# A change to a kernel

A Trainium2 kernel in raw Bass. Each change is traced through the code before it is run; then its result is given, and at the end why.

## The inputs

From the reference program:

~~~python
D_MODEL = 1024
BATCH = 1
SEQ = 128
DEPTH = 2
DEC_BATCH = 1
DEC_SEQ = 128
PAST_LEN = 128
GRID_W = 64
N_EVEN = (DEPTH + 1) // 2
N_ODD = DEPTH // 2
MLA_HEADS = 8
QK_NOPE = 64
QK_ROPE = 32
QK_HEAD = QK_NOPE + QK_ROPE
V_HEAD = 64
Q_LORA = 256
KV_LORA = 128
ROPE_THETA = 10000.0
MLA_WIDTH = MLA_HEADS * V_HEAD
SC_GROUPS = 8
SC_WIDTH = D_MODEL // 2
SC_KERNEL = 3
IN0_WIDTH = Q_LORA + KV_LORA + QK_ROPE + 3 * SC_WIDTH
IN0_SPLITS = (Q_LORA, Q_LORA + KV_LORA, Q_LORA + KV_LORA + QK_ROPE,
              Q_LORA + KV_LORA + QK_ROPE + SC_WIDTH, Q_LORA + KV_LORA + QK_ROPE + 2 * SC_WIDTH)
CONF_KERNEL = 31
D_FF = 2816
N_EXPERTS = 8
TOP_K = 2
D_FF_EXPERT = 3584
Q_BLOCK = 128
EPS = 1e-6
kernel_name = "hybrid_mla_shortconv_conformer_moe_dit_step"
~~~

The reference program's inputs, by name, type and shape:

~~~text
x_prompt: float32 [1, 128, 1024]
x_sample: float32 [1, 128, 1024]
cache_ckv: float32 [1, 1, 128, 128]
cache_kpe: float32 [1, 1, 128, 32]
c: float32 [1, 1024]
c_ctx: float32 [1024]
ada_w: float32 [2, 1024, 6144]
ada_b: float32 [2, 6144]
norm_mix: float32 [2, 1024]
norm_ffn: float32 [2, 1024]
w_in: float32 [1, 1024, 1952]
q_a_norm: float32 [1, 256]
w_qb: float32 [1, 256, 768]
kv_a_norm: float32 [1, 128]
w_kvb: float32 [1, 128, 1024]
q_norm: float32 [1, 96]
k_norm: float32 [1, 96]
w_sc: float32 [1, 3, 512]
w_o: float32 [1, 1024, 1024]
ffn_gu: float32 [1, 1024, 5632]
ffn_down: float32 [1, 2816, 1024]
conv_pw1: float32 [1, 1024, 2048]
conv_pw1_b: float32 [1, 2048]
conv_dw: float32 [1, 31, 1024]
conv_dw_b: float32 [1, 1024]
conv_ln_g: float32 [1, 1024]
conv_ln_b: float32 [1, 1024]
conv_pw2: float32 [1, 1024, 1024]
conv_pw2_b: float32 [1, 1024]
router: float32 [1, 1024, 8]
moe_gu: float32 [1, 8, 1024, 7168]
moe_down: float32 [1, 8, 3584, 1024]
~~~

## The kernel

This version passes the check below. Parts that the changes do not touch are left out, as marked.

~~~python
import concourse.bass as bass
from concourse import mybir
from contextlib import ExitStack
F32 = mybir.dt.float32
F32R = mybir.dt.float32r
I32 = mybir.dt.int32
ALU = mybir.AluOpType
ACT = mybir.ActivationFunctionType
AX = mybir.AxisListType.X
P = 128
D = 1024
KT = D // P
KH = KT // 2
TILES = 2
TOK = TILES * P
# ... lines 16 to 22 left out
D_FF, D_FFE, EXPERTS = 2816, 3584, 8
# ... lines 24 to 37 left out
C_ID, C_BEFORE, C_ONES, C_IOTA = 0, P, 2 * P, 3 * P
# ... lines 39 to 43 left out
C_END = C_ID32 + CG
# ... lines 45 to 55 left out
NORM_C, LAT_C, HEAD_C = 8, 10, 16
# ... lines 57 to 124 left out
def build(nc, t, outs):
    ctx = ExitStack()
    with ctx:
        def sb(name, shape, dt=F32, where=None):
            return (where or ctx).enter_context(nc.sbuf_tensor(name, shape, dt))
# ... lines 130 to 134 left out
        xT = sb("xT", [P, KT, TOK])
        hid = sb("hid", [P, KT, TOK])
        hidH = sb("hidH", [P, KT, TOK], F32R)
        hidL = sb("hidL", [P, KT, TOK], F32R)
        ph = ExitStack()
# ... lines 140 to 142 left out
        ph = ExitStack()
        vTpad = sb("vTpad", [P, SCC, TILES, P + 2], where=ph)
        ph.close()
        ph = ExitStack()
# ... lines 147 to 149 left out
        ph = ExitStack()
        gate = sb("gate", [P, TILES, D], where=ph)
        xrow = sb("xrow", [P, TILES, D], where=ph)
        tokH = sb("tokH", [P, TILES, D], F32R, where=ph)
        tokL = sb("tokL", [P, TILES, D], F32R, where=ph)
# ... lines 155 to 161 stand in the diff
        rt = sb("rt", [P, 16, TILES, EXPERTS], where=ph)
        ecol = sb("ecol", [P, 4], where=ph)
        gcol = sb("gcol", [P, 4], where=ph)
        flag = sb("flag", [1, 1], I32, where=ph)
        ph.close()
        ph = ExitStack()
# ... lines 168 to 180 left out
        ph = ExitStack()
        act = sb("act", [P, 2, UC, TOK], where=ph)
        ph.close()
        ph = ExitStack()
# ... lines 185 to 188 left out
        ph = ExitStack()
# ... lines 190 to 192 left out
        ph = ExitStack()
# ... lines 194 to 197 left out
        const = sb("const", [P, C_END])
        par = sb("par", [P, NPAR])
        cond = sb("cond", [P, KT, 32])
# ... lines 201 to 207 stand in the diff
        row_index = sb("row_index", [P, 2, TILES], I32)
        gate_d = nc.dram_tensor("gate_rows", (TILES, D), F32).ap()
        rows_d = nc.dram_tensor("expert_rows", (KEPT * P + 1, D), F32).ap()
        conv_d = nc.dram_tensor("conv_rows", (PE_TILES * GROUPS, CG, TILES * UROW), F32).ap()
        bank = ctx.enter_context(nc.psum_tensor("bank", [P, 8, 512], F32))
        ident = const[:, C_ID:C_ID + P]
        ones = const[:, C_ONES:C_ONES + P]
        hid4 = hid[:, :, :].rearrange("p k (t n) -> p k t n", t=TILES)
        xhat = hid[:, :, :].rearrange("p k n -> p (k n)").rearrange("p (t d) -> p t d", t=TILES)
# ... lines 217 to 228 left out
        router_w = pcol("router", (KT, EXPERTS))
        sems = {}
        def S(name):
            if name not in sems:
                sems[name] = ctx.enter_context(nc.semaphore(name))
            return sems[name]
        class Steps:
            def __init__(self, eng):
                self.eng, self.n = eng, {}
            def mark(self, ins, name):
                ins.then_inc(S(name), 1)
                self.n[name] = self.n.get(name, 0) + 1
                return self.n[name]
            def do(self, ins, name):
                self.eng.wait_ge(S(name), self.mark(ins, name))
        def cat(ap):
            return ap.rearrange("p a b -> p (a b)")
# ... lines 246 to 275 left out
            return m // 2, (m % 2) * TOK
        def conv_in(k):
# ... lines 278 to 283 stand in the diff
        @block.sync
        def _(sp):
# ... lines 286 to 326 left out
            for h in range(2):
                sp.dma_start(xT[:, h * KH:(h + 1) * KH, :], t["x"][:, h * KH:(h + 1) * KH, :]).then_inc(S(f"x_in{h}"), 16)
# ... lines 329 to 358 left out
            def write_out(passes):
                for i, (h, tt) in enumerate([(h, tt) for h in range(2) for tt in range(TILES)]):
                    cols = slice(h * 512, (h + 1) * 512)
                    sp.wait_ge(S("y_ready"), 4 * passes + i + 1)
                    sp.dma_start(outs[tt][0][:, cols], xrow[:, tt, cols]).then_inc(S("y_out"), 16)
# ... lines 364 to 383 left out
        def _(pool):
            st = Steps(pool)
            st.do(pool.memset(small[:, 0:8], -0.5), "exponent")
            def inverse_root(c0, cw):
                pool.wait_ge(S("ms_ready"), st.n.get("rstd_ready", 0) + 1)
# ... lines 389 to 427 left out
            st.do(pool.tensor_tensor(pw2_gb[:, :, :], mod[:, 1, 2], par[:, b0:b0 + KT].unsqueeze(2).to_broadcast(
                [P, KT, 2]), ALU.mult), "pw2_bias")
            inverse_root(NORM_C, 2)
            pool.wait_ge(S("ln_low"), KT)
            pool.wait_ge(S("residual"), 8)
            st.mark(pool.tensor_tensor(
                xT[:, :, :].rearrange("p k (t n) -> p (k t) n", t=TILES),
                xT[:, :, :].rearrange("p k (t n) -> p (k t) n", t=TILES),
                cat(pw2_gb[:, :, :]).unsqueeze(2).to_broadcast([P, KT * TILES, P]), ALU.add), "x_biased")
            inverse_root(NORM_C, 2)
            pool.wait_ge(S("gate_row"), 2)
            for half, p0 in enumerate((64, 96)):
                pool.dma_start(gate_d[:, half * 512:(half + 1) * 512], gate_b[p0:p0 + TILES, :]).then_inc(S("gate_kept"), 16)
# ... lines 441 to 448 stand in the diff
            for e in range(KEPT):
                pool.wait_ge(S("out_high"), 2 * e + 2)
# ... lines 451 to 464 left out
        def _(a):
            st = Steps(a)
            a.dma_start(par[:, :], t["params"]).then_inc(S("par_in"), 16)
            a.dma_start(const[:, :], t["table"]).then_inc(S("const_in"), 16)
            a.dma_start(zc[:, 2, :], t["cache_ckv"]).then_inc(S("cache_in"), 16)
            a.dma_start(kpe[:, 2, :], t["cache_kpe"]).then_inc(S("cache_in"), 16)
            def high_part(n, w=PIECE):
# ... lines 472 to 475 left out
                a.activation(high[:, n % SPLITS, 0:w], raw[:, m % RAWS, 0:w], ACT.Copy).then_inc(S("high_ready"), 1)
            def named(*piece):
                high_part(NUM[piece], width(piece))
            def square_pair(i, p):
                if i:
                    a.wait_ge(S("residual"), 4 * (i - 1) + p + 1)
                else:
                    a.wait_ge(S(f"x_in{p // 2}"), 16)
                st.mark(a.activation(hid[:, 2 * p:2 * p + 2, :], xT[:, 2 * p:2 * p + 2, :], ACT.Square), "sq")
            def modulate_latents(i, k):
                l, w = i // 2, i % 2
                a.wait_ge(S("t_ready"), 4 * i + k // 2 + 1)
                if i:
                    a.wait_ge(S("aff_ready"), i)
                else:
                    a.wait_ge(S("aff0_ready"), k // 2 + 1)
                st.mark(a.activation(hid4[:, k, 1, :], hid4[:, k, 1, :], ACT.Identity,
                                     bias=mod[:, l, 3 * w, k, 1:2], scale=aff[:, k, 1:2]), "hid_lat")
            def hidden_high(i, k):
                a.wait_ge(S("hid_ctx"), KT * i + k + 1)
                a.wait_ge(S("hid_lat"), KT * i + k + 1)
# ... lines 497 to 563 left out
            def head_transposes_out(i):
                dst = qT[:, i] if i < 2 else kT[:, i - 2]
                g = COLS["head_gain"][0] + (0, 1, 2, 3, 2)[i]
                for half in range(2):
                    a.wait_ge(S("heads_T"), 2 * i + half + 1)
# ... lines 569 to 681 left out
            for p in range(4):
                a.wait_ge(S("ln_scaled"), p + 1)
                for k in (2 * p, 2 * p + 1):
                    g, b = COLS["ln_g"][0] + k, COLS["ln_b"][0] + k
                    st.mark(a.activation(hid[:, k, :], hid[:, k, :], ACT.Silu, bias=par[:, b:b + 1],
                                         scale=par[:, g:g + 1]), "ln_silu")
                for k in (2 * p, 2 * p + 1):
                    a.wait_ge(S("ln_silu"), k + 1)
                    st.mark(a.activation(hidH[:, k, :], hid[:, k, :], ACT.Copy), "ln_high")
            named("pw2", 1, 0)
            named("pw2", 1, 1)
            def first_expert(kind, u):
                i = NUM_E[(kind, u)]
                n, m = N_DENSE + i, N_SPLIT + i
                a.wait_ge(S(f"raw_in{n % RAWS}"), expert_value(N_DENSE, i)[0])
# ... lines 697 to 721 stand in the diff
                            a.wait_ge(S("gathered"), 8 * q + 4 * part + g + 1)
                            a.activation(cat(dst[:, 2 * g:2 * g + 2, :]), bank[:, (6, 7, 0, 1)[g], :],
                                         ACT.Copy).then_inc(S("slot_ready"), 1)
                def gather_out(e):
                    for part, dst in enumerate((slotH, slotL)):
                        for kh in range(2):
                            i = 2 * part + kh
                            a.wait_ge(S("gathered"), e * 4 + (4 * ge + i + 1))
                            a.activation(dst[:, kh * KH:(kh + 1) * KH, :],
                                         bank[:, (6, 0)[part] + kh, :].rearrange("p (k n) -> p k n", k=KH),
                                         ACT.Copy).then_inc(S("slot_ready"), 1)
                def part(e, kind, u):
# ... lines 734 to 738 left out
                    a.activation(high[:, m % SPLITS, :], raw[:, n % RAWS, :], ACT.Copy).then_inc(S("high_ready"), 1)
# ... lines 740 to 742 left out
                def act_high(e, w):
                    a.wait_ge(S("e_T"), e * UNITS_E + (ge * UNITS_E + w + 1))
                    if w >= 2:
                        a.wait_ge(S("piece_used"), e * PER_E + (split + NUM_E[("d", w - 2)] + 1))
                    a.activation(upH[:, w % 2, :, 0:P], bank[:, 2 + w % 2, 0:UNIT].rearrange(
                        "p (c n) -> p c n", c=UC), ACT.Copy).then_inc(S("e_high"), 1)
                def parts(e, i0, i1, last=True):
                    for i in range(i0, i1):
                        if i < PER_E:
                            part(e, *STREAM_E[i])
                        elif not last:
                            part(e + 1, *STREAM_E[i - PER_E])
                def body(e, last):
                    for u in range(1, UNITS_E):
                        parts(e, ahead(u - 1), ahead(u), last)
                        silu(e, u)
                        act_high(e, u - 1)
                        if u == 5 and (last or passes):
# ... lines 761 to 770 stand in the diff
                        gather_out(e + 1)
                    if not last and not passes and e % 2:
                        pair_gather_out((e + 1) // 2)
                    parts(e, PER_E + 2, PER_E + LEAD - 1, last)
                    for h in range(2):
                        if h:
                            a.wait_ge(S("piece_used"), e * PER_E + (split + PER_E))
                        else:
                            a.wait_ge(S("half_down"), e + (ge + 1))
# ... lines 780 to 785 left out
                        a.activation(dst[:, h * 512:(h + 1) * 512], bank[:, 4 + h, :], ACT.Copy).then_inc(
                            S("out_high"), 1)
# ... lines 788 to 804 stand in the diff
                    st.mark(a.activation(small[:, 2:4], small[:, 0:2], ACT.Exp), "top2_exp")
                    parts(0, 4, LEAD - 1)
# ... lines 807 to 822 left out
        def _(v):
            st = Steps(v)
            def low_part(n, w=PIECE):
                v.wait_ge(S("high_ready"), n + 1)
                v.tensor_tensor(low[:, STREAM[SPLIT[n]] % RAWS, 0:w], raw[:, STREAM[SPLIT[n]] % RAWS, 0:w],
                                high[:, n % SPLITS, 0:w].bitcast(F32), ALU.subtract).then_inc(S("low_ready"), 1)
# ... lines 829 to 838 left out
            def scaled(i, p):
                v.wait_ge(S("bc_ready"), (1, 3, 4, 6)[i])
                st.mark(v.tensor_tensor(hid[:, 2 * p:2 * p + 2, :], xT[:, 2 * p:2 * p + 2, :],
                                        bank[:, 7, TOK:2 * TOK].unsqueeze(1).to_broadcast([P, 2, TOK]), ALU.mult),
                        "t_ready")
# ... lines 844 to 866 left out
            def modulate_context(i, k):
                l, w = i // 2, i % 2
                v.wait_ge(S("t_ready"), 4 * i + k // 2 + 1)
                st.mark(v.tensor_scalar(hid4[:, k, 0, :], hid4[:, k, 0, :], aff[:, k, 0:1], mod[:, l, 3 * w, k, 0:1],
                                        ALU.mult, ALU.add), "hid_ctx")
# ... lines 872 to 920 left out
            def residual(i, between={}):
                l, vec = ((0, 2), (0, 5), (1, 2))[i]
                for p in range(4):
                    if p == 3:
                        squares_added(i + 1, 1)
                        if i != 1:
                            squares_added(i + 1, 2)
                            squares_folded()
                    if p in between:
                        between[p]()
                    pair_done(i, p)
                    for m in (2 * p, 2 * p + 1):
                        b, c0 = pw2_bank(m) if i == 2 else wide_bank(m)
                        for tt in range(TILES):
                            xs = xT[:, m, tt * P:(tt + 1) * P]
                            last = m % 2 and tt == TILES - 1
                            st.mark(v.scalar_tensor_tensor(xs, bank[:, b, c0 + tt * P:c0 + (tt + 1) * P],
                                                           mod[:, l, vec, m, tt:tt + 1], xs, ALU.mult, ALU.add),
                                    "residual" if last else "res_part")
# ... lines 940 to 1025 left out
            def heads_norm(i):
                h = heads_raw[:, i % 2]
                v.wait_ge(S("rstd_ready"), 3 + i)
# ... lines 1029 to 1242 left out
            def first_expert(kind, u):
                i = NUM_E[(kind, u)]
                n, m = N_DENSE + i, N_SPLIT + i
                v.wait_ge(S("high_ready"), m + 1)
                v.tensor_tensor(low[:, n % RAWS, :], raw[:, n % RAWS, :],
# ... lines 1248 to 1292 stand in the diff
                st.do(v.tensor_scalar(rows, rows, -float(KEPT * P + 1), None, ALU.add), "route_part")
                st.do(v.tensor_scalar(kept, r(POS), float(P), None, ALU.is_le), "route_part")
                st.do(v.tensor_tensor(rows, rows, kept, ALU.mult), "route_part")
                st.do(v.memset(rows[:, :, KEPT:EXPERTS], 0.0), "route_part")
                for j, mask in enumerate((MASK1, MASK2)):
                    st.do(v.tensor_tensor(kept, rows, r(mask), ALU.mult), "route_part")
                    st.do(v.tensor_reduce(small[:, 8 + 2 * j:10 + 2 * j], kept, AX, ALU.add), "route_part")
                st.do(v.tensor_scalar(small[:, 8:12], small[:, 8:12], float(KEPT * P), None, ALU.add), "route_part")
                st.do(v.tensor_copy(row_index[:, :, :].rearrange("p j t -> p (j t)"), small[:, 8:12]), "index_ready")
                v.wait_ge(S("top2_exp"), 1)
                st.do(v.tensor_scalar(small[:, 4:6], small[:, 2:4], 1.0, None, ALU.add), "route_part")
                st.do(v.reciprocal(small[:, 4:6], small[:, 4:6]), "route_part")
                st.do(v.tensor_tensor(small[:, 6:8], small[:, 2:4], small[:, 4:6], ALU.mult), "route_part")
                st.do(v.tensor_tensor(r(MASK1), r(MASK1), wide(4), ALU.mult), "route_part")
                st.do(v.tensor_tensor(r(MASK2), r(MASK2), wide(6), ALU.mult), "route_part")
                st.do(v.tensor_tensor(r(G), r(MASK1), r(MASK2), ALU.add), "route_part")
                st.do(v.tensor_copy(route[:, 0:EXPERTS, 2:4].rearrange("p e t -> p t e"), r(G)), "route_part")
                st.do(v.tensor_copy(flag[0:1, 0:1], small[0:1, 14:15]), "flag_ready")
            def experts(first, split, passes):
                ge = passes * EXPERTS
                def pick_of(e):
                    def count(m):
                        return e * 3 + (3 * ge + m)
                    v.tensor_copy(ecol[:, 0:2], route[:, bass.ds(e, 1), 0:2].rearrange("p a b -> p (a b)")
                                  ).then_inc(S("ecol_ready"), 1)
                    v.wait_ge(S("ecol_ready"), count(1))
# ... lines 1319 to 1336 stand in the diff
                    i = NUM_E[(kind, u)]
                    n, m = first + i, split + i
                    v.wait_ge(S("high_ready"), e * PER_E + (m + 1))
                    v.tensor_tensor(low[:, n % RAWS, :], raw[:, n % RAWS, :],
                                    high[:, m % SPLITS, :].bitcast(F32), ALU.subtract).then_inc(S("low_ready"), 1)
                def up(e, u):
                    v.wait_ge(S("e_silu"), e * UNITS_E + (ge * UNITS_E + u + 1))
                    v.tensor_tensor(eact[:, u % 2, :], eact[:, u % 2, :], bank[:, u % 2, UNIT:2 * UNIT],
                                    ALU.mult).then_inc(S("e_act"), 1)
                def act_low(e, w):
                    v.wait_ge(S("e_high"), e * UNITS_E + (ge * UNITS_E + w + 1))
                    v.tensor_tensor(upL[:, w % 2, :, 0:P],
                                    bank[:, 2 + w % 2, 0:UNIT].rearrange("p (c n) -> p c n", c=UC),
                                    upH[:, w % 2, :, 0:P].bitcast(F32), ALU.subtract).then_inc(S("e_low"), 1)
                def parts(e, i0, i1, last=True):
                    for i in range(i0, i1):
                        if i < PER_E:
                            part(e, *STREAM_E[i])
                        elif not last:
                            part(e + 1, *STREAM_E[i - PER_E])
                def body(e, last):
                    for u in range(1, UNITS_E):
                        parts(e, ahead(u - 1), ahead(u), last)
                        up(e, u)
                        act_low(e, u - 1)
                        if u == 5 and not last and passes:
# ... lines 1363 to 1369 stand in the diff
                        if last and not passes and 3 <= u <= 6:
                            kept_experts(u - 3)
# ... lines 1372 to 1382 left out
                    for h in range(2):
                        v.wait_ge(S("out_high"), e * 2 + (2 * ge + h + 1))
                        v.tensor_tensor(outL[:, h * 512:(h + 1) * 512], bank[:, 4 + h, :],
                                        outH[:, h * 512:(h + 1) * 512].bitcast(F32), ALU.subtract).then_inc(
# ... lines 1387 to 1406 left out
                def kept_experts(step):
                    j, tt, add = step // 4, step // 2 % 2, step % 2
                    if step == 0:
                        v.wait_ge(S("gate_in"), 32)
                        v.wait_ge(S("x_row"), TILES)
# ... lines 1412 to 1419 left out
                def earlier_experts(step):
# ... lines 1421 to 1425 left out
                    else:
                        st.do(v.tensor_tensor(xrow[:, tt, :], xrow[:, tt, :], xhat[:, tt, :], ALU.add), "y_gated")
# ... lines 1428 to 1430 left out
                    parts(0, 0, LEAD)
                    up(0, 0)
# ... lines 1433 to 1439 stand in the diff
                    parts(0, LEAD - 1, LEAD)
                    gate_values()
# ... lines 1442 to 1453 left out
        def _(pe):
# ... lines 1455 to 1504 left out
            def tile_sums(src, b, c0, first, last):
                for tt in range(TILES):
                    ins = pe.matmul(bank[:, b, c0 + tt * P:c0 + (tt + 1) * P], src[:, tt * P:(tt + 1) * P], ones,
                                    start=first and tt == 0, stop=last and tt == 1)
                return ins
            def norm_sum(i, p):
# ... lines 1511 to 1517 left out
                for k in ((6, 7) if p == 3 else (0, 1) if p == 1 or i == 0 else (4, 5) if i == 2 else (0,)):
                    ins = tile_sums(hid[:, k, :], 7, 0, k == 0, k == KT - 1)
                if p == 3:
                    st.mark(ins, "norm_sum")
            def broadcast(b, c0, root, n, count):
                pe.wait_ge(S("rstd_ready"), count)
                for i in range(n):
                    last = pe.matmul(bank[:, b, c0 + i * P:c0 + (i + 1) * P],
                                     small[:, root + i:root + i + 1].to_broadcast([P, P]), ident, start=i == 0,
                                     stop=i == n - 1)
                st.mark(last, "bc_ready")
            def spare(b, c0, n):
                for _ in range(n):
                    pe.matmul(bank[:, b, c0:c0 + P], ident, const[:, 0:P], start=True, stop=True)
            def chunk(piece, kk0, out_of, rows, by_tile, after, starts, between={}):
# ... lines 1533 to 1539 left out
                for m, k in order:
                    kk = kk0 + k
# ... lines 1542 to 1554 left out
            def split_ready(i):
                def rows(kk):
                    pe.wait_ge(S("n_low"), KT * i + kk + 1)
# ... lines 1558 to 1627 left out
            def heads_transposed(i, halves=(0, 1)):
                pe.wait_ge(S("heads_normed"), i + 1)
                for half in halves:
                    if i or half:
                        pe.wait_ge(S("heads_out"), 2 * i + half)
# ... lines 1633 to 1725 left out
            def unit_product(piece, kk0, b0, rows):
# ... lines 1727 to 1730 left out
                for k in range(KH):
                    kk = kk0 + k
# ... lines 1733 to 1797 left out
            def ln_sums(ks, first, last):
                for k in ks:
                    ins = pe.matmul(bank[:, 7, 0:TOK], ones, hid[:, k, :], start=first and k == ks[0],
# ... lines 1801 to 1821 left out
            broadcast(5, 0, NORM_C, TILES, 10)
# ... lines 1823 to 1826 left out
            def ln_rows(kk):
                pe.wait_ge(S("ln_low"), kk + 1)
            chunk(("pw2", 0, 0), 0, pw2_out(0), ln_rows, False, {}, 0)
            for kk in range(KH, KT):
                ln_rows(kk)
            ada_sum(5)
# ... lines 1833 to 1861 stand in the diff
                for k in range(KT):
# ... lines 1863 to 1871 stand in the diff
            pe.matmul(bank[:, 6, EXPERTS:2 * EXPERTS], before, rt[:, M, 1], start=False, stop=True)
# ... lines 1873 to 1881 stand in the diff
                    pe.wait_ge(S("pickR_ready"), e + (ge + 1))
                    for part, src in enumerate((tokH, tokL)):
                        if part:
                            pe.wait_ge(S("tok_low"), TILES)
                        for kh in range(2):
                            for k in range(KH):
                                kk = kh * KH + k
                                for tt in range(TILES):
                                    last = pe.matmul(bank[:, (6, 0)[part] + kh, k * P:(k + 1) * P],
# ... lines 1891 to 1896 stand in the diff
                        if part:
                            pe.wait_ge(S("tok_low"), TILES)
                        for g in range(4):
                            if part:
                                pe.wait_ge(S("slot_ready"), 8 * q + g + 1)
                            elif g == 2:
                                pe.wait_ge(S("tok_low"), 1)
                            for k in range(2):
                                kk = 2 * g + k
                                for tt in range(TILES):
                                    last = pe.matmul(bank[:, (6, 7, 0, 1)[g], k * TOK:(k + 1) * TOK],
                                                     src[:, tt, kk * P:(kk + 1) * P], pickR[:, tt, :],
                                                     start=k == 0 and tt == 0, stop=k == 1 and tt == TILES - 1)
                            last.then_inc(S("gathered"), 1)
                def half(e):
# ... lines 1912 to 1923 stand in the diff
                        last.then_inc(S("piece_used"), 1)
                def gate_up_first(e):
                    if passes:
                        pe.wait_ge(S("slot_ready"), e * 4 + (4 * ge + 4))
                    else:
                        pe.wait_ge(S("slot_ready"), 8 * (e // 2) + 8)
                    gate_up(e, 0)
                def e_T(e, u):
                    pe.wait_ge(S("e_act"), e * UNITS_E + (ge * UNITS_E + u + 1))
                    if u >= 2:
                        pe.wait_ge(S("e_low"), e * UNITS_E + (ge * UNITS_E + u - 1))
# ... lines 1935 to 1938 left out
                def e_down(e, u):
                    m = split + NUM_E[("d", u)]
                    ready(e, m)
                    pe.wait_ge(S("e_low"), e * UNITS_E + (ge * UNITS_E + u + 1))
# ... lines 1943 to 1952 left out
                def body(e, last_expert):
                    for u in range(1, UNITS_E):
                        gate_up(e, u)
# ... lines 1956 to 1959 left out
                            pe.wait_ge(S("out_high"), 2 * e)
                        if u >= 2:
# ... lines 1962 to 1968 stand in the diff
                        pe.wait_ge(S("back_ready"), e + 2)
                        gather(e + 1)
                    if not last_expert and not passes and e % 2:
                        pair_gather((e + 1) // 2)
                    e_down(e, UNITS_E - 2)
                    e_down(e, UNITS_E - 1)
                    if not last_expert:
                        gate_up_first(e + 1)
# ... lines 1977 to 1986 left out
                                      start=False, stop=True).then_inc(S("scattered"), 1)
                if passes:
# ... lines 1989 to 1997 stand in the diff
                else:
                    for e in range(EXPERTS - 1):
# ... lines 2000 to 2026 left out
        for tt in range(TILES):
# ... lines 2028 to 2105 left out
~~~

## The check

Each version is built for the chip and then run in the instruction-level simulator with its race detector on. The run must end, and the outputs must be finite and agree with the reference within bounds. A version can fail by a data race, a semaphore race, a deadlock, NaN or inf, wrong values, a read of memory that it has not written, or a refusal by the build. The simulator fills memory that was never written with NaN and refuses most reads of bytes that still belong to an earlier tile. The race detector takes semaphore waits and drains, with what follows from them, as order. Queue order serves between TensorE's matmuls and transposes, except in the row-tile case below; on another engine it does not order a compute instruction's write after an earlier compute instruction's read, whatever the distance. It also counts as data races, when nothing orders them, two engines on one PSUM bank and 32-partition quadrant, reads included; two matmuls from different row tiles of one tiling mode into one bank and quadrant; and two Pool instructions in which different Q7 cores both read or both write the same 16 partitions, the cores being counted from each operand's start partition. A wait on an engine's compute instruction covers its earlier compute instructions. Most reads of SBUF or PSUM bytes last written under another tensor's name are refused, padding included.

## Change 1, to the kernel above

~~~diff
--- before.py
+++ after.py
@@ -155,7 +155,12 @@
         outH = sb("outH", [P, D], F32R, where=ph)
         outL = sb("outL", [P, D], F32R, where=ph)
         eact = sb("eact", [P, 2, UNIT], where=ph)
-        pick = sb("pick", [P, TILES, 2 * P], where=ph)
+        wr = sb("wr", [P, KT, TILES, EXPERTS], where=ph)
+        above = sb("above", [P, TILES, EXPERTS, EXPERTS], where=ph)
+        level = sb("level", [P, TILES, EXPERTS, EXPERTS], where=ph)
+        lower = sb("lower", [P, EXPERTS, EXPERTS], where=ph)
+        shift_w = sb("shift_w", [P, TILES * EXPERTS], where=ph)
+        shift_lg = sb("shift_lg", [P, TILES, EXPERTS], where=ph)
         pickR = sb("pickR", [P, TILES, 2 * P], F32R, where=ph)
         backR = sb("backR", [P, TILES, P], F32R, where=ph)
         route = sb("route", [P, EXPERTS, 4], where=ph)
@@ -201,7 +206,6 @@
         mod = sb("mod", [P, 2, 6, KT, 2])
         aff = sb("aff", [P, KT, 2])
         gate_b = sb("gate_b", [P, 512])
-        lgT = sb("lgT", [EXPERTS, TOK])
         pw2_gb = sb("pw2_gb", [P, KT, 2])
         ada4 = sb("ada4", [P, 512])
         small = sb("small", [P, 160])
@@ -278,6 +282,9 @@
             return uV[:, k] if k < DVE_TILES else uP[:, k - DVE_TILES]
         def conv_tiles(u):
             return max(UC * u, DVE_TILES) - DVE_TILES, UC * (u + 1) - DVE_TILES
+        first_gather = [(part, g) for g in range(4) for part in range(2)]
+        def first_gather_bank(part, g):
+            return g if part else 6 + g % 2
         def kept_rows(e):
             return kept[:, e % 2, :]
         block = ctx.enter_context(nc.Block())
@@ -441,8 +448,7 @@
             pool.wait_ge(S("gate_kept"), 32)
             for tt in range(TILES):
                 pool.dma_start(gate[:, tt, :], gate_d[tt:tt + 1, :].partition_broadcast(P)).then_inc(S("gate_in"), 16)
-            pool.wait_ge(S("tok_T"), TILES)
-            pool.wait_ge(S("logits"), 1)
+            pool.wait_ge(S("tok_T"), 4)
             st.mark(pool.memset(xhat[:, :, :], 0.0), "y_part")
             pool.wait_ge(S("y_part"), 1)
             pool.dma_start(rows_d[KEPT * P:KEPT * P + 1, :], xhat[0:1, 0, :]).then_inc(S("zero_row"), 16)
@@ -697,25 +703,33 @@
                 a.wait_ge(S("piece_used"), m - SPLITS + 1)
                 a.activation(high[:, m % SPLITS, :], raw[:, n % RAWS, :], ACT.Copy).then_inc(S("high_ready"), 1)
             first_expert("a", 0)
+            square_pair(3, 0)
+            square_pair(3, 1)
+            first_expert("b", 0)
+            square_pair(3, 2)
+            square_pair(3, 3)
+            def row_out(tt):
+                a.wait_ge(S("x_T"), tt + 1)
+                st.mark(a.activation(xrow[:, tt, :], cat(bank[:, 4:6, :]), ACT.Copy), "x_row")
+            def token_high(p):
+                a.wait_ge(S("tok_T"), p + 1)
+                st.mark(a.activation(tokH[:, :, 2 * p * P:2 * (p + 1) * P],
+                                     bank[:, p, :].rearrange("p (t n) -> p t n", t=TILES), ACT.Copy), "tok_high")
+            first_expert("a", 1)
+            row_out(0)
             for p in range(4):
-                square_pair(3, p)
-            first_expert("b", 0)
-            for k in range(KT):
-                modulate_latents(3, k)
-            first_expert("a", 1)
-            a.wait_ge(S("logits_T"), 1)
-            st.mark(a.activation(lgT[:, :], bank[0:EXPERTS, 6, 0:TOK], ACT.Copy), "logits_out")
-            for tt in range(TILES):
-                a.wait_ge(S("tok_T"), tt + 1)
-                st.mark(a.activation(tokH[:, tt, :], cat(bank[:, 2 * tt:2 * tt + 2, :]), ACT.Copy), "tok_high")
+                modulate_latents(3, 2 * p)
+                modulate_latents(3, 2 * p + 1)
+                if p:
+                    token_high(p - 1)
+            token_high(3)
             def experts(first, split, passes):
                 ge = passes * EXPERTS
-                def picked(e):
-                    a.wait_ge(S("pick_ready"), e + (ge + 1))
-                    a.activation(pickR[:, :, 0:P], pick[:, :, 0:P], ACT.Copy).then_inc(S("pickR_ready"), 1)
-                def pair_picked(q):
-                    a.wait_ge(S("pick_ready"), 2 * q + 2)
-                    a.activation(pickR[:, :, :], pick[:, :, :], ACT.Copy).then_inc(S("pickR_ready"), 2)
+                def first_gather_out():
+                    for i, (part, g) in enumerate(first_gather):
+                        a.wait_ge(S("gathered"), i + 1)
+                        a.activation(cat((hidH, hidL)[part][:, 2 * g:2 * g + 2, :]),
+                                     bank[:, first_gather_bank(part, g), :], ACT.Copy).then_inc(S("slot_ready"), 1)
                 def pair_gather_out(q):
                     for part, dst in enumerate((hidH, hidL)):
                         for g in range(4):
@@ -761,10 +775,6 @@
                             a.wait_ge(S("back_T"), e + 2 if passes else 1)
                             a.activation(cat(backR[:, :, :]), bank[:, 6, 0:TILES * P], ACT.Copy).then_inc(
                                 S("back_ready"), 1)
-                        if u == 7 and not last and passes:
-                            picked(e + 1)
-                        if u == 7 and not last and not passes and e % 2:
-                            pair_picked((e + 1) // 2)
                     parts(e, ahead(UNITS_E - 1), PER_E + 2, last)
                     act_high(e, UNITS_E - 1)
                     if not last and passes:
@@ -788,17 +798,11 @@
                     if not last:
                         parts(e, PER_E + LEAD - 1, PER_E + LEAD, last)
                         silu(e + 1, 0)
-                def row_out(tt):
-                    a.wait_ge(S("x_T"), tt + 1)
-                    st.mark(a.activation(xrow[:, tt, :], cat(bank[:, 4:6, :]), ACT.Copy), "x_row")
                 if passes:
                     parts(0, 0, LEAD)
-                    picked(0)
                     gather_out(0)
                 else:
-                    pair_picked(0)
-                    row_out(0)
-                    pair_gather_out(0)
+                    first_gather_out()
                     parts(0, 3, 4)
                     row_out(1)
                     a.wait_ge(S("top2_diff"), 1)
@@ -1248,45 +1252,77 @@
                                 high[:, m % SPLITS, :].bitcast(F32), ALU.subtract).then_inc(S("low_ready"), 1)
             first_expert("a", 0)
             gain_scale(3)
+            st.mark(v.tensor_tensor(wr[:, :, :, :], router_w.unsqueeze(2).to_broadcast([P, KT, TILES, EXPERTS]),
+                                    aff[:, :, :].unsqueeze(3).to_broadcast([P, KT, TILES, EXPERTS]), ALU.mult),
+                    "router_ready")
+            st.do(v.tensor_tensor(above[:, :, :, :],
+                                  mod[:, 1, 3].rearrange("p k t -> p t k").unsqueeze(2).to_broadcast(
+                                      [P, TILES, EXPERTS, KT]),
+                                  router_w.rearrange("p k e -> p e k").unsqueeze(1).to_broadcast(
+                                      [P, TILES, EXPERTS, KT]), ALU.mult), "route_part")
+            st.mark(v.tensor_reduce(shift_w[:, :].rearrange("p (t e) -> p t e", t=TILES), above[:, :, :, :], AX, ALU.add),
+                    "router_ready")
+            iota_e = const[:, C_IOTA:C_IOTA + EXPERTS]
+            st.do(v.tensor_tensor(lower[:, :, :], iota_e.unsqueeze(1).to_broadcast([P, EXPERTS, EXPERTS]),
+                                  iota_e.unsqueeze(2).to_broadcast([P, EXPERTS, EXPERTS]), ALU.is_lt), "route_part")
             v.wait_ge(S("x_biased"), 1)
-            residual(2)
+            def shift_read():
+                v.wait_ge(S("shift_T"), 1)
+                st.do(v.tensor_copy(shift_lg[:, :, :], bank[:, 4, 0:TILES * EXPERTS].rearrange(
+                    "p (t e) -> p t e", t=TILES)), "shift_read")
+            residual(2, {2: lambda: first_expert("b", 0), 3: shift_read})
             norm_sums_read(3)
-            for p in range(4):
+            def hidden_pair(p):
                 scaled(3, p)
                 for k in (2 * p, 2 * p + 1):
                     modulate_context(3, k)
-            first_expert("b", 0)
-            LG, M1, EQ, MASK1, LG2, MASK2, G, M, BACK, POS = range(10)
+            LG, CNT, MASK1, LG2, MASK2, G, M, POS = range(8)
             r = lambda i: rt[:, i]
             iota8 = const[:, C_IOTA:C_IOTA + EXPERTS].unsqueeze(1).to_broadcast([P, TILES, EXPERTS])
             def wide(c0):
                 return small[:, c0:c0 + TILES].unsqueeze(2).to_broadcast([P, TILES, EXPERTS])
-            logits = bank[:, 7, 0:TILES * EXPERTS].rearrange("p (t e) -> p t e", t=TILES)
-            iota_back = r(BACK)[:, 0].unsqueeze(1).to_broadcast([P, TILES, EXPERTS])
-            st.do(v.tensor_scalar(r(BACK)[:, 0], const[:, C_IOTA:C_IOTA + EXPERTS], -float(EXPERTS), None, ALU.add),
+            partial = bank[:, 6, 0:TILES * EXPERTS].rearrange("p (t e) -> p t e", t=TILES)
+            v.wait_ge(S("logits"), 1)
+            v.wait_ge(S("rstd_ready"), 11)
+            for tt in range(TILES):
+                st.mark(v.scalar_tensor_tensor(r(LG)[:, tt], partial[:, tt], small[:, NORM_C + tt:NORM_C + tt + 1],
+                                               shift_lg[:, tt], ALU.mult, ALU.add), "route_part")
+            v.wait_ge(S("route_part"), st.n["route_part"])
+            other = r(LG).unsqueeze(2).to_broadcast([P, TILES, EXPERTS, EXPERTS])
+            own = r(LG).unsqueeze(3).to_broadcast([P, TILES, EXPERTS, EXPERTS])
+            st.mark(v.tensor_tensor(level[:, :, :, :], other, own, ALU.is_ge), "route_part")
+            st.mark(v.tensor_tensor(above[:, :, :, :], other, own, ALU.is_gt), "route_part")
+            v.wait_ge(S("route_part"), st.n["route_part"])
+            st.do(v.tensor_tensor(level[:, :, :, :], level[:, :, :, :],
+                                  lower[:, :, :].unsqueeze(1).to_broadcast([P, TILES, EXPERTS, EXPERTS]), ALU.mult),
                   "route_part")
-            def first_of_max(src, c_max, c_idx, out):
-                st.do(v.tensor_reduce(small[:, c_max:c_max + TILES], src, AX, ALU.max), "route_part")
-                st.do(v.tensor_tensor(r(EQ), src, wide(c_max), ALU.is_equal), "route_part")
-                st.do(v.scalar_tensor_tensor(r(EQ), r(EQ), -float(EXPERTS), iota8, ALU.mult, ALU.add), "route_part")
-                st.do(v.tensor_reduce(small[:, c_idx:c_idx + TILES], r(EQ), AX, ALU.min), "route_part")
-                st.do(v.tensor_tensor(r(out), iota_back, wide(c_idx), ALU.is_equal), "route_part")
-            def token_low(tt):
-                v.wait_ge(S("tok_high"), tt + 1)
-                st.mark(v.tensor_tensor(tokL[:, tt, :], cat(bank[:, 2 * tt:2 * tt + 2, :]),
-                                        tokH[:, tt, :].bitcast(F32), ALU.subtract), "tok_low")
-            v.wait_ge(S("logits"), 1)
-            first_of_max(logits, 8, 12, MASK1)
-            st.do(v.scalar_tensor_tensor(r(LG2), r(MASK1), -3.0e38, logits, ALU.mult, ALU.add), "route_part")
-            first_of_max(r(LG2), 10, 12, MASK2)
-            st.do(v.tensor_tensor(r(M), r(MASK1), r(MASK2), ALU.add), "chosen")
-            st.do(v.tensor_tensor(small[:, 0:2], small[:, 10:12], small[:, 8:10], ALU.subtract), "top2_diff")
-            token_low(0)
+            st.mark(v.tensor_tensor(above[:, :, :, :], above[:, :, :, :], level[:, :, :, :], ALU.max), "route_part")
+            scaled(3, 0)
+            v.wait_ge(S("route_part"), st.n["route_part"])
+            st.mark(v.tensor_reduce(r(CNT), above[:, :, :, :], AX, ALU.add), "route_part")
+            modulate_context(3, 0)
+            v.wait_ge(S("route_part"), st.n["route_part"])
+            st.mark(v.tensor_scalar(r(M), r(CNT), 2.0, None, ALU.is_lt), "chosen")
+            modulate_context(3, 1)
+            v.wait_ge(S("chosen"), 1)
+            hidden_pair(1)
+            def token_low(p):
+                v.wait_ge(S("tok_high"), p + 1)
+                st.mark(v.tensor_tensor(tokL[:, :, 2 * p * P:2 * (p + 1) * P],
+                                        bank[:, p, :].rearrange("p (t n) -> p t n", t=TILES),
+                                        tokH[:, :, 2 * p * P:2 * (p + 1) * P].bitcast(F32), ALU.subtract), "tok_low")
             v.wait_ge(S("slots"), 1)
             pos = bank[:, 6, 0:TILES * EXPERTS].rearrange("p (t e) -> p t e", t=TILES)
             st.do(v.scalar_tensor_tensor(r(POS), pos, 1.0, r(M), ALU.add, ALU.mult), "route_part")
             st.do(v.tensor_scalar(route[:, 0:EXPERTS, 0:2].rearrange("p e t -> p t e"), r(POS), -1.0, None, ALU.add),
                   "route_part")
+            def top2_values():
+                st.mark(v.tensor_scalar(r(MASK1), r(CNT), 0.0, None, ALU.is_equal), "route_part")
+                st.mark(v.tensor_scalar(r(MASK2), r(CNT), 1.0, None, ALU.is_equal), "route_part")
+                st.do(v.tensor_reduce(small[:, 8:10], r(LG), AX, ALU.max), "route_part")
+                st.do(v.tensor_tensor(r(LG2), r(LG), r(MASK2), ALU.mult), "route_part")
+                st.do(v.tensor_reduce(small[:, 10:12], r(LG2), AX, ALU.add), "route_part")
+                st.do(v.tensor_tensor(small[:, 0:2], small[:, 10:12], small[:, 8:10], ALU.subtract), "top2_diff")
             def gate_values():
                 rows, kept = rt[:, 10], rt[:, 11]
                 st.do(v.scalar_tensor_tensor(rows, iota8, float(P), r(POS), ALU.mult, ALU.add), "route_part")
@@ -1319,18 +1355,18 @@
                     v.tensor_scalar(ecol[:, 0:2], ecol[:, 0:2], -float(passes * P), None, ALU.add).then_inc(
                         S("ecol_ready"), 1)
                     v.wait_ge(S("ecol_ready"), count(2))
-                    v.tensor_scalar(pick[:, 0, 0:P], const[:, C_IOTA:C_IOTA + P], ecol[:, 0:1], None,
+                    v.tensor_scalar(pickR[:, 0, 0:P], const[:, C_IOTA:C_IOTA + P], ecol[:, 0:1], None,
                                     ALU.is_equal).then_inc(S("ecol_ready"), 1)
-                    v.tensor_scalar(pick[:, 1, 0:P], const[:, C_IOTA:C_IOTA + P], ecol[:, 1:2], None,
-                                    ALU.is_equal).then_inc(S("pick_ready"), 1)
-                    v.wait_ge(S("pick_ready"), e + (ge + 1))
+                    v.tensor_scalar(pickR[:, 1, 0:P], const[:, C_IOTA:C_IOTA + P], ecol[:, 1:2], None,
+                                    ALU.is_equal).then_inc(S("pickR_ready"), 1)
+                    v.wait_ge(S("pickR_ready"), e + (ge + 1))
                 def pick_pair(q):
                     for w in range(2):
                         for tt in range(TILES):
-                            ins = v.tensor_scalar(pick[:, tt, w * P:(w + 1) * P], const[:, C_IOTA:C_IOTA + P],
+                            ins = v.tensor_scalar(pickR[:, tt, w * P:(w + 1) * P], const[:, C_IOTA:C_IOTA + P],
                                                   route[:, 2 * q + w, tt:tt + 1], None, ALU.is_equal)
                             if w and tt:
-                                ins.then_inc(S("pick_ready"), 2)
+                                ins.then_inc(S("pickR_ready"), 2)
                             else:
                                 ins.then_inc(S("ecol_ready"), 2)
                 def part(e, kind, u):
@@ -1363,7 +1399,7 @@
                             v.wait_ge(S("back_T"), e + 2)
                             pick_of(e + 1)
                         if u == 5 and not last and not passes and e % 2:
-                            v.wait_ge(S("pickR_ready"), e + 1)
+                            v.wait_ge(S("gathered"), 4 * (e + 1))
                             pick_pair((e + 1) // 2)
                         if last and passes and 7 <= u <= 10:
                             earlier_experts(u - 7)
@@ -1433,7 +1469,13 @@
                 else:
                     pick_pair(0)
                     st.do(v.tensor_reduce(small[:, 14:15], bank[:, 6, 16:16 + EXPERTS], AX, ALU.max), "slots_read")
+                    token_low(0)
+                    hidden_pair(2)
                     token_low(1)
+                    hidden_pair(3)
+                    token_low(2)
+                    token_low(3)
+                    top2_values()
                     first_expert("a", 1)
                     parts(0, 3, LEAD - 1)
                     up(0, 0)
@@ -1833,29 +1875,22 @@
             chunk(("pw2", 0, 1), 4, pw2_out(0), None, True, {(1, KH - 1): "out_pair"}, 0)
             chunk(("pw2", 1, 0), 0, pw2_out(1), None, False, {}, 0)
             chunk(("pw2", 1, 1), 4, pw2_out(1), None, True, {(1, KH - 1): "out_pair"}, 0)
+            pe.wait_ge(S("router_ready"), 2)
+            st.mark(pe.matmul(bank[:, 4, 0:TILES * EXPERTS], ones, shift_w[:, :], start=True, stop=True), "shift_T")
+            def logits_pair(p):
+                pe.wait_ge(S("residual"), 8 + p + 1)
+                for k in (2 * p, 2 * p + 1):
+                    for tt in range(TILES):
+                        last = pe.matmul(bank[:, 6, tt * EXPERTS:(tt + 1) * EXPERTS], xT[:, k, tt * P:(tt + 1) * P],
+                                         wr[:, k, tt, :], start=k == 0 and tt == 0, stop=k == KT - 1 and tt == TILES - 1)
+                if p == 3:
+                    st.mark(last, "logits")
+            logits_pair(0)
+            logits_pair(1)
             norm_sum(3, 2)
-            spare(4, 0, 4)
+            logits_pair(2)
             norm_sum(3, 3)
-            spare(4, 0, 4)
-            broadcast(7, TOK, NORM_C, TILES, 11)
-            spare(4, 0, 6)
-            for k in range(KT):
-                pe.wait_ge(S("hid_ctx"), 3 * KT + k + 1)
-                pe.wait_ge(S("hid_lat"), 3 * KT + k + 1)
-                last = pe.matmul(bank[0:EXPERTS, 6, 0:TOK], router_w[:, k, :], hid[:, k, :], start=k == 0,
-                                 stop=k == KT - 1)
-            st.mark(last, "logits_T")
-            spare(4, 0, 4)
-            pe.wait_ge(S("logits_out"), 1)
-            for tt in range(TILES):
-                last = pe.transpose(bank[:, 7, tt * EXPERTS:(tt + 1) * EXPERTS], lgT[:, tt * P:(tt + 1) * P],
-                                    ident[0:EXPERTS, 0:EXPERTS])
-            st.mark(last, "logits")
-            for tt in range(TILES):
-                for k in range(KT):
-                    last = pe.transpose(bank[:, 2 * tt + k // 4, (k % 4) * P:(k % 4 + 1) * P],
-                                        hid[:, k, tt * P:(tt + 1) * P], ident)
-                st.mark(last, "tok_T")
+            logits_pair(3)
             def x_transposed(tt):
                 if tt:
                     pe.wait_ge(S("x_row"), tt)
@@ -1863,9 +1898,22 @@
                     last = pe.transpose(bank[:, 4 + k // 4, (k % 4) * P:(k % 4 + 1) * P],
                                         xT[:, k, tt * P:(tt + 1) * P], ident)
                 st.mark(last, "x_T")
-            spare(5, 0, 3)
+            def tokens_transposed(p):
+                for k in (2 * p, 2 * p + 1):
+                    pe.wait_ge(S("hid_ctx"), 3 * KT + k + 1)
+                    pe.wait_ge(S("hid_lat"), 3 * KT + k + 1)
+                for tt in range(TILES):
+                    for k in range(2):
+                        last = pe.transpose(bank[:, p, (2 * tt + k) * P:(2 * tt + k + 1) * P],
+                                            hid[:, 2 * p + k, tt * P:(tt + 1) * P], ident)
+                st.mark(last, "tok_T")
+            pe.wait_ge(S("shift_read"), 1)
+            x_transposed(0)
+            broadcast(7, TOK, NORM_C, TILES, 11)
+            spare(3, 0, 6)
+            tokens_transposed(0)
             pe.wait_ge(S("chosen"), 1)
-            M = 7
+            M = 6
             before = const[:, C_BEFORE:C_BEFORE + P]
             pe.matmul(bank[:, 6, 0:EXPERTS], before, rt[:, M, 0], start=True, stop=True)
             pe.matmul(bank[:, 6, EXPERTS:2 * EXPERTS], ones, rt[:, M, 0], start=True, stop=False)
@@ -1873,9 +1921,8 @@
             pe.matmul(bank[:, 6, 2 * EXPERTS:3 * EXPERTS], ones, rt[:, M, 0], start=True, stop=False)
             st.mark(pe.matmul(bank[:, 6, 2 * EXPERTS:3 * EXPERTS], ones, rt[:, M, 1], start=False, stop=True),
                     "slots")
-            x_transposed(0)
-            spare(7, 2 * P, 3)
-            pe.wait_ge(S("slots_read"), 1)
+            for p in range(1, 4):
+                tokens_transposed(p)
             def experts(first, split, passes):
                 ge = passes * EXPERTS
                 def gather(e):
@@ -1891,6 +1938,26 @@
                                                      src[:, tt, kk * P:(kk + 1) * P], pickR[:, tt, 0:P],
                                                      start=tt == 0, stop=tt == TILES - 1)
                             last.then_inc(S("gathered"), 1)
+                def first_pair_gather():
+                    pe.wait_ge(S("pickR_ready"), 2)
+                    pe.wait_ge(S("slots_read"), 1)
+                    pe.wait_ge(S("t_ready"), 16)
+                    for part, g in first_gather:
+                        if part:
+                            pe.wait_ge(S("tok_low"), g + 1)
+                        else:
+                            pe.wait_ge(S("tok_high"), g + 1)
+                            if g >= 2:
+                                pe.wait_ge(S("slot_ready"), 2 * (g - 2) + 1)
+                        if (part, g) == (0, 3):
+                            x_transposed(1)
+                        for k in range(2):
+                            kk = 2 * g + k
+                            for tt in range(TILES):
+                                last = pe.matmul(bank[:, first_gather_bank(part, g), k * TOK:(k + 1) * TOK],
+                                                 (tokH, tokL)[part][:, tt, kk * P:(kk + 1) * P], pickR[:, tt, :],
+                                                 start=k == 0 and tt == 0, stop=k == 1 and tt == TILES - 1)
+                        last.then_inc(S("gathered"), 1)
                 def pair_gather(q):
                     pe.wait_ge(S("pickR_ready"), 2 * q + 2)
                     for part, src in enumerate((tokH, tokL)):
@@ -1912,12 +1979,14 @@
                     return 0 if passes else (e % 2) * P
                 def ready(e, m):
                     pe.wait_ge(S("low_ready"), e * PER_E + (m + 1))
-                def gate_up(e, u):
+                def gate_up(e, u, slots=False):
                     for kh, kind in enumerate("ab"):
                         m = split + NUM_E[(kind, u)]
                         ready(e, m)
                         for k in range(KH):
                             kk = kh * KH + k
+                            if slots and k % 2 == 0:
+                                pe.wait_ge(S("slot_ready"), kk + 2)
                             last = mm3(bank[:, u % 2, :], hidH[:, kk, half(e):half(e) + P], hidL[:, kk, half(e):half(e) + P],
                                        w_slot(high, m % SPLITS, (KH, 512))[:, k, :],
                                        w_slot(low, low_slot(m), (KH, 512))[:, k, :], kk == 0, kk == KT - 1)
@@ -1962,7 +2031,7 @@
                             e_down(e, u - 2)
                         if u == 3 and (last_expert or passes):
                             for tt in range(TILES):
-                                last = pe.transpose(bank[:, 6, tt * P:(tt + 1) * P], pick[:, tt, half(e):half(e) + P], ident)
+                                last = pe.transpose(bank[:, 6, tt * P:(tt + 1) * P], pickR[:, tt, half(e):half(e) + P].bitcast(F32), ident)
                             last.then_inc(S("back_T"), 1)
                     e_T(e, UNITS_E - 1)
                     if not last_expert and passes:
@@ -1989,9 +2058,11 @@
                     pe.wait_ge(S("y_part"), 5)
                     gather(0)
                 else:
-                    pair_gather(0)
-                    x_transposed(1)
-                gate_up_first(0)
+                    first_pair_gather()
+                if passes:
+                    gate_up_first(0)
+                else:
+                    gate_up(0, 0, True)
                 if passes:
                     with pe.Fori(0, EXPERTS - 1) as e:
                         body(e, False)
~~~

### Trace

1. The diff, hunk by hunk.
 - Allocation: `pick` goes; `wr`, `above`, `level`, `lower`, `shift_w`, `shift_lg` come, in the phase memory. `lgT` goes.
 - `first_gather` order and `first_gather_bank`: banks 6 and 7 for high parts, bank g for low parts.
 - Pool: `xhat` memset waits `tok_T` 4, no longer `logits`.
 - ACT: squares interleaved with `first_expert`; `row_out(0)` moved up; `token_high(p)` per bank; `picked` and `pair_picked` removed; `first_gather_out` added.
 - DVE: router weights scaled, shift logits, rank by comparison, `hidden_pair`, `token_low(p)`, `top2_values`; picks written straight into `pickR`.
 - PE: `shift_T` in bank 4, logits from `xT` in bank 6, token transposes in banks 0 to 3, `first_pair_gather`, `gate_up` with slot waits, `back_T` from `pickR`.

2. Space. `pick` took 2*256*4 = 2048 bytes per partition. The new tensors take 512+512+512+256+64+64 = 1920. The phase shrinks, as does the persistent part, so no limit is approached.

3. Algebra of the logits. `wr` is router times `aff`, `shift_w` sums `mod[:, 1, 3]` times router over k, and `shift_T` sums it over partitions through `ones`. `partial * rstd + shift_lg` equals the old logits. `small[:, NORM_C+tt]` is per token on the partition, because `broadcast` multiplies it by `ident` to spread it along columns. In the rank, `other` indexes e' and `own` indexes e; `lower[e, e']` is e' < e, so a tie goes to the lower index. CNT is 0 for the first and 1 for the second, `M` is CNT < 2. M is index 6 in `range(8)` and PE sets `M = 6`. Values agree.

4. Operand shapes. The widest new operands have three free dimensions, for example `router_w.unsqueeze(2)` with steps (8, 0, 1) and `other` with (8, 0, 1). The Trainium skill's page on DVE scalar operands gives the two-tensor layout as three 3-D patterns; partitions come separately from dim 0. F32R output on DVE already occurs with `tokL` and `outL`. The `back_T` transpose reads `pickR` bitcast to F32 with an F32 identity and bank. These close.

5. DVE ordering inside the router. `above` is first written with `do`, read by the reduce with only a mark, and rewritten by `is_gt`; between them `lower` is a `do`, whose wait covers the earlier reduce. `level` multiply, max, reduce and `is_lt` each follow `v.wait_ge(S("route_part"), st.n["route_part"])`. `chosen` is awaited before M is used. `MASK2` is marked only, but the following `do` on the maximum covers it. `wr` reads `aff` right after `gain_scale(3)`; does that function wait for its own write? Its body is left out, so this stays an open point, not a finding.

6. Written bits in bank 6. `logits_pair(0)` starts only at k=0, tt=0; that clears the bank's bits, so tt=1 at k=0 overwrites its columns, and the remaining k accumulate. As the PSUM page of the Trainium skill has it, one start per bank with disjoint columns is sound. `norm_sum` accumulates in bank 7 meanwhile, a different bank. The `slots` matmuls overwrite bank 6 after `chosen`, which covers DVE's reads of `partial`.

7. Banks 4 and 5. `shift_T` writes bank 4 after `router_ready` 2; `shift_read` is a `do`; `x_transposed(0)` waits `shift_read` 1. Whether anything read bank 4 or 6 just before, such as `pw2_bank` or the `ada_sum` outputs, rests on left-out lines. The old code put spares in bank 4 during the last residual pair, which fits bank 4 being free then, but proves nothing for the earlier pairs. No printed line shows a conflict.

8. Deadlock around residual(2). DVE before p=2 runs `first_expert("b", 0)`, needing ACT's high part, which follows `square_pair(3, 0)` and `(3, 1)`: residual 9 and 10, both marked at p=0, 1. Before p=3 `shift_read` needs `shift_T`, which needs only the pw2 chunks and `router_ready`. `squares_added` for pair 2 needs residual 11, already marked. No cycle.

9. Deadlock around tokens. PE: `x_transposed(0)`, broadcast, `tokens_transposed(0)` needing `hid_ctx` 26 and `hid_lat` 26. DVE gives `hid_ctx` 26 before waiting `slots`; ACT gives `hid_lat` 26 after `row_out(0)`, whose `x_T` 1 came earlier. ACT p=1 needs `t_ready` 14 from `hidden_pair(1)`. `token_low(0)` needs `tok_high` 1, given at the end of p=1; then `hidden_pair(2)` releases ACT p=2, `token_low(1)` follows `tok_high` 2, and `hidden_pair(3)` releases p=3. The last transposes follow. It drains.

10. First gather. Order: (0,0) bank 6, (1,0) bank 0, (0,1) bank 7, (1,1) bank 1, (0,2) bank 6, (1,2) bank 2, (0,3) bank 7, (1,3) bank 3. `slots_read` closes bank 6, `t_ready` 16 closes bank 7. For g=2, `slot_ready` 1 is the copy of (0,0); for g=3, 3 is the copy of (0,1). A low part waits `tok_low` g+1, and `token_low(g)` itself waited `tok_high` g+1, so bank g has no reader left. ACT waits `gathered` i+1, eight in all, so pair q still starts from 8q.

11. `gate_up(0, 0, True)`. Waits are 2, 4, 6, 8 at kk 0, 2, 4, 6; `hidL` group g is copy 2g+2. Bank 0's own gather is copy 2, so the first wait covers that too.

12. Reuse of `pickR`. At e=1, u=5 DVE waits `gathered` 8, all of pair 0; at e=3, 16. In the second pass `back_T` e+2 stands, and PE reads `pickR` for gather(e) before those transposes. `pickR_ready` reaches 8 in the first pass, then e+9, now from DVE alone.

13. Pool's memset of `xhat`, which is `hid`: `tok_T` 4 follows all transposes, and those follow `hid_ctx` and `hid_lat` 32. Logits no longer read `hid`. `top2_values` overwrites `small[:, 8:10]`; PE's broadcast read is covered by `bc_ready` in `scaled`.

14. Weighing. No printed line yields a fault. The riskiest new access is the first gather into banks 0 to 3, 6 and 7, closed by `tok_low`, `slots_read`, `t_ready` and `slot_ready`. The residue is a possible race on left-out lines: `aff` after `gain_scale`, or an old reader of bank 4 or 6. The forecast is a pass.

Verdict before the run: it passes the check (chance of passing: 70 in 100).

### Result

The version passed the check. It also gave the right result on a Trainium2 chip.

## Why change 1 passed

A near version failed with a data race:

~~~text
PsumBankConflict: PSUM bank conflict (core 0): DVE READ(bank) and the earlier PE WRITE(bank) both use PSUM bank 7, partitions 0-31, and nothing orders them: the earlier instruction is PE instruction #3406 and engine DVE is only synchronized with PE instructions through #3400.
Prior Instruction I-10708 :  PE Matmult out=[dt.float32@bank_set+3584:[[4096, 128], [1, 128]]] in=[dt.float32@const_set:[[618, 128], [1, 128]], dt.float32@const_set:[[618, 128], [1, 128]]] start_tensor_calc=True stop_tensor_calc=True tile_size=(128, 128) tile_position=(0, 0) 
[cut]
~~~

From that version to this one:

~~~diff
--- before.py
+++ after.py
@@ -1911,5 +1911,5 @@
             x_transposed(0)
             broadcast(7, TOK, NORM_C, TILES, 11)
-            spare(7, 0, 6)
+            spare(3, 0, 6)
             tokens_transposed(0)
             pe.wait_ge(S("chosen"), 1)
~~~

The place most easily broken is the filler after the last norm broadcast. `broadcast(7, TOK, NORM_C, TILES, 11)` marks `bc_ready` on its last matmul, and DVE's `scaled(3, p)` waits for that mark before reading `bank[:, 7, TOK:2 * TOK]`. Filler issued afterwards is not covered by that wait, so, with nothing else here ordering it against those reads, it must avoid bank 7. `spare(3, 0, 6)` does: tokens reach bank 3 only with `tokens_transposed(3)`, later on the same PE queue, and the printed readers of those tokens wait on `tok_T` 4 or `tok_high` 4. Earlier users of bank 3 are left out.

The near version had `spare(7, 0, 6)`. The message's PE write at `bank_set+3584` is bank 7, column 0 (7 * 512), 128 columns, with both inputs from `const`: the form of a spare. DVE was synchronized through #3400 and the write is #3406, six later, matching six spares behind the marked matmul. The DVE reader's line is cut; it is likely a `scaled(3, p)` read. Its columns 256 to 511 miss the spare's 0 to 127, but the rule goes by bank and 32-partition quadrant. That rule is in the message and the check, and the Trainium skill's PSUM page states it for the hardware. The chip run gave the right result; the near version on a chip is not run.

The trace in hindsight. Step 10 came nearest to the deciding point: it closes the first gather's writes to bank 7 with `t_ready` 16, the end of the `scaled` reads. The recount agrees: `scaled(3, 3)` is the sixteenth mark. The trace never examined `spare(3, 0, 6)`, a new write between the broadcast and those reads; step 9 walks past it and step 14 names the first gather as riskiest. That gap is the place the near version broke. Steps 5 and 7 left `gain_scale` and earlier users of banks 4 and 6 open because lines are left out; the pass settles them for the checker, and shows the same for bank 3, which was not raised.

To carry over. When filler matmuls are moved or added after a marked matmul, check their bank against every engine still reading: a wait on the mark does not cover later PE writes, and disjoint columns of one bank and quadrant still conflict.
